# A change to a kernel

A Trainium2 kernel in Tile. Each change is traced through the code before it is run; then its result is given, and at the end why.

## The inputs

From the reference program:

~~~python
D_MODEL = 1024
BATCH = 1
SEQ = 512
DEPTH = 2
MLA_HEADS = 4
MLA_Q_LORA = 384
MLA_KV_LORA = 256
MLA_NOPE_DIM = 128
MLA_ROPE_DIM = 64
MLA_V_DIM = 128
MLA_WIDTH = MLA_HEADS * MLA_V_DIM
ROPE_THETA = 10000.0
Q_BLOCK = 128
MLSTM_HEADS = 4
MLSTM_HEAD_DIM = 64
MLSTM_WIDTH = MLSTM_HEADS * MLSTM_HEAD_DIM
MLSTM_CONV = 5
MLSTM_CHUNK = 64
FNET_GROUPS = 4
FNET_GROUP_DIM = 64
FNET_WIDTH = FNET_GROUPS * FNET_GROUP_DIM
MIX_WIDTH = MLA_WIDTH + MLSTM_WIDTH + FNET_WIDTH
IN_SPLITS = (MLA_Q_LORA, MLA_KV_LORA, MLA_ROPE_DIM, MLSTM_WIDTH, MLSTM_WIDTH, MLSTM_WIDTH, 4 * MLSTM_HEADS, FNET_WIDTH)
D_IN = MLA_Q_LORA + MLA_KV_LORA + MLA_ROPE_DIM + 3 * MLSTM_WIDTH + 4 * MLSTM_HEADS + FNET_WIDTH
D_FF = 2816
PLE_DIM = 256
EPS = 1e-6
kernel_name = 'hybrid_mla_mlstm_fnet_macaron_encoder'
~~~

The reference program's inputs, by name, type and shape:

~~~text
x: float32 [1, 512, 1024]
p: float32 [2, 1, 512, 256]
positions: int32 [1, 512]
ffn1_norm: float32 [2, 1024]
ffn1_w_gate: float32 [2, 1024, 2816]
ffn1_w_up: float32 [2, 1024, 2816]
ffn1_w_down: float32 [2, 2816, 1024]
mix_norm: float32 [2, 1024]
w_in: float32 [2, 1024, 1744]
mla_q_norm: float32 [2, 384]
mla_w_uq: float32 [2, 384, 768]
mla_kv_norm: float32 [2, 256]
mla_w_ukv: float32 [2, 256, 1024]
mlstm_conv_w: float32 [2, 5, 256]
mlstm_conv_b: float32 [2, 256]
mlstm_w_q: float32 [2, 4, 64, 64]
mlstm_w_k: float32 [2, 4, 64, 64]
mlstm_i_bias: float32 [2, 2, 4]
mlstm_f_bias: float32 [2, 2, 4]
mlstm_head_norm: float32 [2, 256]
mlstm_skip: float32 [2, 256]
fnet_w: float32 [2, 4, 64, 64]
fnet_b: float32 [2, 256]
w_out: float32 [2, 1024, 1024]
ffn2_norm: float32 [2, 1024]
ffn2_w_gate: float32 [2, 1024, 2816]
ffn2_w_up: float32 [2, 1024, 2816]
ffn2_w_down: float32 [2, 2816, 1024]
ple_gate_norm: float32 [2, 1024]
ple_w_gate: float32 [2, 1024, 1024]
ple_w_proj: float32 [2, 256, 1024]
ple_post_norm: float32 [2, 1024]
final_norm: float32 [1024]
~~~

## The kernel

This version passes the check below. Parts that the changes do not touch are left out, as marked.

~~~python
import math
from contextlib import ExitStack
import numpy as np
import concourse.bass as bass
import concourse.tile as tile
from concourse import mybir
from concourse._compat import with_exitstack
F32 = mybir.dt.float32
F32R = mybir.dt.float32r
I32 = mybir.dt.int32
AF = mybir.ActivationFunctionType
ALU = mybir.AluOpType
AX = mybir.AxisListType
P = 128
L = 2
D = 1024
T = 512
NT = T // P
NK = D // P
DFF = 2816
NF = DFF // P
QL = 384
KVL = 256
NH = 4
PLE = 256
EPS = 1e-6
HALF = T // 2
LEAD = 5
NB = HALF + 2
CHUNK = 8 * P
MLA_SCALE = (128 + 64) ** -0.5
_G = {}
# ... lines 33 to 37 left out
GW = _off
NG = L * GW + 8
C_ID = 0
C_ID2 = C_ID + P
C_DFT = C_ID2 + 64
C_INV = C_DFT + 2 * P
C_SGN = C_INV + 1
C_N = C_SGN + 1
TWO_PI = 2.0 * math.pi
# ... lines 47 to 49 left out
CH = {}
_n = 0
def _chunks(name, count):
    global _n
    CH[name] = _n
    _n += count
_chunks("f1gu", 2 * NF)
_chunks("f1d", NF)
_chunks("inN", 3)
_chunks("inT", 10)
_chunks("inF", 2)
_chunks("small", 1)
_chunks("ukvv", 1)
_chunks("uqr", 2)
_chunks("ukq", NH)
_chunks("out", 8)
_chunks("f2gu", 2 * NF)
_chunks("f2d", NF)
_chunks("proj", 2)
_chunks("gate", 8)
NCH = _n
@with_exitstack
def trunk(ctx: ExitStack, tc, xT, pT, pos, W, gains, cst, dftc, out):
    nc = tc.nc
    pools = lambda name, bufs, **kw: ctx.enter_context(tc.tile_pool(name=name, bufs=bufs, **kw))
# ... lines 75 to 77 left out
    wp = pools("wp", 3)
    sp = pools("sp", 2)
    ps = pools("ps", 4, space=bass.MemoryType.PSUM)
    def bank(tag="ps"):
        return ps.tile([P, T], F32, tag=tag, name=tag)
    mm = nc.tensor.matmul
    V, S, G = nc.vector, nc.scalar, nc.gpsimd
    gv = cp.tile([P, NG], F32, name="gv")
    nc.gpsimd.dma_start(gv, gains)
    cs = cp.tile([P, C_N], F32, name="cs")
    ident = cs[:, C_ID:C_ID + P]
    ones = cp.tile([P, 1], F32, name="ones")
    V.memset(ones, 1.0)
    onesr = cp.tile([P, 1], F32R, name="onesr")
    S.copy(onesr, ones)
    ident2 = cp.tile([P, 64], F32R, name="ident2")
    def late_constants():
        S.copy(ident2, cs[:, C_ID2:C_ID2 + 64])
    def gcol(l, name, i=0):
        o, _ = _G[name]
        c = l * GW + o + i
        return gv[:, c:c + 1]
    def lo_of(lo, x, hi):
        V.tensor_tensor(lo, x, hi.bitcast(F32), op=ALU.subtract)
    def split(hi, lo, x):
        S.copy(hi, x)
        lo_of(lo, x, hi)
    ahead = {}
    def stream(l, c, width=CHUNK):
        if (l, c) in ahead:
            return ahead.pop((l, c))
        raw = wp.tile([P, width], F32, tag="wraw", name="wraw", bufs=2)
        nc.sync.dma_start(raw, W[l, c, :, 0:width])
        hi = wp.tile([P, width], F32R, tag="whi", name="whi")
        lo = wp.tile([P, width], F32R, tag="wlo", name="wlo")
        split(hi, lo, raw)
        return hi, lo
    def stream_pieces(l, c, n):
        raw = wp.tile([P, CHUNK], F32, tag="wraw", name="wraw", bufs=2)
        hi = wp.tile([P, CHUNK], F32R, tag="whi", name="whi")
        lo = wp.tile([P, CHUNK], F32R, tag="wlo", name="wlo")
        for i in range(n):
            b = slice(i * CHUNK // n, (i + 1) * CHUNK // n)
            nc.sync.dma_start(raw[:, b], W[l, c, :, b])
            split(hi[:, b], lo[:, b], raw[:, b])
            yield hi, lo
    def mm3(o, wh, wl, xh, xl, first, last):
        mm(o, wh, xh, start=first, stop=False)
        mm(o, wh, xl, start=False, stop=False)
        mm(o, wl, xh, start=False, stop=last)
    def rsqrt(y, v, n):
        s = sp.tile([P, n], I32, tag="rs_i", name="rs_i")
        V.tensor_single_scalar(s, v.bitcast(I32), 1, op=ALU.arith_shift_right)
        g = sp.tile([P, n], I32, tag="rs_g", name="rs_g")
        V.tensor_scalar(g, s, -1.0, 1597463007.0, op0=ALU.mult, op1=ALU.add)
        g = g.bitcast(F32)
        for i in range(3):
            a = sp.tile([P, n], F32, tag="rs_a", name="rs_a")
            V.scalar_tensor_tensor(a, g, -0.5, g, op0=ALU.mult, op1=ALU.mult)
            V.tensor_tensor(a, a, v, op=ALU.mult)
            t = y if i == 2 else sp.tile([P, n], F32, tag="rs_y", name="rs_y")
            V.scalar_tensor_tensor(t, a, 1.5, g, op0=ALU.add, op1=ALU.mult)
            g = t
    class Norm:
        def __init__(self, n):
            self.n, self.acc = n, None
        def add(self, x):
            if self.acc is None:
                self.acc = sp.tile([P, T], F32, tag="sqacc", name="sqacc")
                S.activation(self.acc, x, AF.Square)
            else:
                sq = sp.tile([P, T], F32, tag="sq", name="sq", bufs=1)
                S.activation(sq, x, AF.Square)
                V.tensor_tensor(self.acc, self.acc, sq, op=ALU.add)
        def tok(self, by=None):
            pt = bank("pm")
            for c in range(NT):
                mm(pt[:, c:c + 1], self.acc[:, c * P:(c + 1) * P], ones, start=True, stop=True)
            var = sp.tile([P, NT], F32, tag="var", name="var")
            r = sp.tile([P, NT], F32, tag="rtok", name="rtok", bufs=4)
            if by is None:
                V.tensor_scalar(var, pt[:, 0:NT], 1.0 / self.n, EPS, op0=ALU.mult, op1=ALU.add)
            else:
                V.scalar_tensor_tensor(var, pt[:, 0:NT], 1.0 / self.n, by, op0=ALU.mult, op1=ALU.mult)
                V.tensor_tensor(var, var, by, op=ALU.mult)
                V.tensor_scalar(var, var, EPS, None, op0=ALU.add)
            rsqrt(r, var, NT)
            if by is not None:
                V.tensor_tensor(r, r, by, op=ALU.mult)
            return r
        def wide(self, pool):
            def tile(tag, dt=F32):
                return pool.tile([P, T], dt, tag=tag, name=tag, bufs=1)
            hi, lo = tile("nhi", F32R), tile("nlo", F32R)
            split(hi, lo, self.acc)
            pt = bank("pm")
            mm(pt, onesr.to_broadcast([P, P]), hi, start=True, stop=False)
            mm(pt, onesr.to_broadcast([P, P]), lo, start=False, stop=True)
            v, a = tile("nv"), tile("na")
            V.tensor_scalar(v, pt, 1.0 / self.n, EPS, op0=ALU.mult, op1=ALU.add)
            rb = sp.tile([P, T], F32, tag="rbc", name="rbc", bufs=3)
            g = rb.bitcast(I32)
            V.tensor_single_scalar(a.bitcast(I32), v.bitcast(I32), 1, op=ALU.arith_shift_right)
            V.tensor_scalar(g, a.bitcast(I32), -1.0, 1597463007.0, op0=ALU.mult, op1=ALU.add)
            for _ in range(3):
                V.scalar_tensor_tensor(a, rb, -0.5, rb, op0=ALU.mult, op1=ALU.mult)
                V.tensor_tensor(a, a, v, op=ALU.mult)
                V.scalar_tensor_tensor(rb, a, 1.5, rb, op0=ALU.add, op1=ALU.mult)
            return rb
        def bc(self, r, scale=1.0):
            pb = bank("pm")
            for c in range(NT):
                nc.tensor.transpose(pb[:, c * P:(c + 1) * P], r[:, c:c + 1].to_broadcast([P, P]), ident)
            rb = sp.tile([P, T], F32, tag="rbc", name="rbc", bufs=3)
            S.activation(rb, pb, AF.Copy, scale=scale)
            return rb
    cosT = cp.tile([P, T], F32, name="cosT")
    sinT = cp.tile([P, T], F32, name="sinT")
    def rope_tables():
        def tile(tag, dt=F32, bufs=None):
            return sp.tile([P, T], dt, tag=tag, name="rope", bufs=bufs)
        pi = tile("sq", I32, 1)
        nc.scalar.dma_start(pi, pos)
        r = tile("rbc", bufs=3)
        V.tensor_copy(r, pi)
        V.tensor_scalar(r, r, cs[:, C_INV:C_INV + 1], None, op0=ALU.mult)
        k = tile("rbc", bufs=3)
        V.tensor_scalar(k, r, 1.0 / TWO_PI, None, op0=ALU.mult)
        big = 1.5 * 2.0 ** 23
        V.tensor_scalar(k, k, big, None, op0=ALU.add)
        V.tensor_scalar(k, k, -big, None, op0=ALU.add)
        k1 = tile("sqacc")
        big1 = 1.5 * 2.0 ** 34
        V.tensor_scalar(k1, k, big1, None, op0=ALU.add)
        V.tensor_scalar(k1, k1, -big1, None, op0=ALU.add)
        k0 = tile("sqacc")
        V.tensor_tensor(k0, k, k1, op=ALU.subtract)
        for m, cc in ((k1, _c1), (k0, _c1), (k1, _c2), (k0, _c2), (k, _c3)):
            V.scalar_tensor_tensor(r, m, -cc, r, op0=ALU.mult, op1=ALU.add)
        V.tensor_scalar(r, r, math.pi, -math.pi, op0=ALU.min, op1=ALU.max)
        sn = tile("sq", bufs=1)
        S.activation(sn, r, AF.Sin)
        S.activation(r, r, AF.Sin, scale=0.5)
        V.tensor_scalar(sinT, sn, cs[:, C_SGN:C_SGN + 1], None, op0=ALU.mult)
        V.tensor_tensor(r, r, r, op=ALU.mult)
        V.tensor_scalar(cosT, r, -2.0, 1.0, op0=ALU.mult, op1=ALU.add)
    h = hp.tile([P, NK, T], F32, name="h")
    class Stage:
        def __init__(self, g):
            self.g, self.norm = g, Norm(D)
            self.hi, self.lo = [None] * NK, [None] * NK
        def chunk(self, m, norm=True):
            xh = xp.tile([P, T], F32R, tag="xh", name="xh", bufs=NK)
            S.activation(xh, h[:, m], AF.Copy, scale=self.g(m))
            xl = xp.tile([P, T], F32R, tag="xl", name="xl", bufs=NK)
            V.scalar_tensor_tensor(xl, h[:, m], self.g(m), xh.bitcast(F32), op0=ALU.mult, op1=ALU.subtract)
            self.hi[m], self.lo[m] = xh, xl
            if norm:
                self.norm.add(h[:, m])
        def tok(self):
            self.rt = self.norm.tok()
        def bc(self):
            self.rb = self.norm.bc(self.rt)
    def blocks(o, hi, lo, st, base=0):
        for k in range(NK):
            b = slice((base + k) * P, (base + k + 1) * P)
            mm3(o, hi[:, b], lo[:, b], st.hi[k], st.lo[k], k == 0, k == NK - 1)
    def ffn(l, cgu, cd, st, nxt, first=False):
        with tc.tile_pool(name="ap", bufs=2) as ap:
            acts, todo = [], []
            ready = 3 if first else 0
            def gated(pg, pu):
                t = ap.tile([P, T], F32, tag="t", name="t")
                V.tensor_tensor(t, pg, st.rb, op=ALU.mult)
                S.activation(t, t, AF.Silu)
                a = ap.tile([P, T], F32, tag="a", name="a")
                V.tensor_tensor(a, pu, t, op=ALU.mult)
                ah = ap.tile([P, T], F32R, tag="ah", name="ah", bufs=NF)
                al = ap.tile([P, T], F32R, tag="al", name="al", bufs=NF)
                split(ah, al, a)
                acts.append((ah, al))
            for f in range(NF):
                ps2 = []
                for i in range(2):
                    wh, wl = stream(l, cgu + 2 * f + i)
                    ps2.append(bank("pm" if i else "ps"))
                    blocks(ps2[i], wh, wl, st)
                    if 2 * f + i == ready:
                        st.rb = st.norm.wide(ap)
                todo.append(ps2)
                if 2 * f + 1 > ready + 1:
                    for x in todo:
                        gated(*x)
                    todo = []
                if first and f == 3:
                    late_constants()
                    rope_tables()
            cur, at = None, -1
            for m in range(NK):
                py = bank("pm" if m % 2 else "ps")
                for f in range(NF):
                    b = m * NF + f
                    if b // 8 != at:
                        at = b // 8
                        cur = stream(l, cd + at)
                    c = slice((b % 8) * P, (b % 8 + 1) * P)
                    mm3(py, cur[0][:, c], cur[1][:, c], acts[f][0], acts[f][1], f == 0, f == NF - 1)
                y = ap.tile([P, T], F32, tag="t", name="t")
                V.tensor_tensor(y, py, st.rb, op=ALU.mult)
                V.scalar_tensor_tensor(h[:, m], y, 0.5, h[:, m], op0=ALU.mult, op1=ALU.add)
                nxt.chunk(m)
    def mix(l, st, nxt):
        with tc.tile_pool(name="mp", bufs=1) as mp, tc.manual_schedule(engines={mybir.EngineType.PE}):
            SLOTS = {"t2": 5, "tm": 3, "w1": 6, "sx": 4, "cx": 4, "m": 8, "hs": 2, "lat": 10}
            def t2(name, tag="t2", dt=F32):
                return mp.tile([P, T], dt, tag=tag, name=name, bufs=SLOTS[tag])
            def pair(name, tag):
                return t2(name + "h", tag, F32R), t2(name + "l", tag, F32R)
            def xpair():
                return (xp.tile([P, T], F32R, tag="xh", name="xh", bufs=NK),
                        xp.tile([P, T], F32R, tag="xl", name="xl", bufs=NK))
            def inT(i, tag="ps"):
                wh, wl = stream(l, CH["inT"] + i)
                pt = bank(tag)
                blocks(pt, wh, wl, st)
                return pt
            ys = [None] * NK
            def tokens(first, n, width, after=()):
                per = -(-NK // n)
                pns = [bank() for _ in range(NT)]
                for k in range(NK):
                    if k % per == 0:
                        wh, wl = stream(l, first + k // per, width * min(per, NK - k))
                    b = slice((k % per) * width, (k % per + 1) * width)
                    for c in range(NT):
                        ts = slice(c * P, (c + 1) * P)
                        xh, xl, pn = st.hi[k][:, ts], st.lo[k][:, ts], pns[c][:, 0:width]
                        mm(pn, xh, wh[:, b], start=k == 0, stop=False)
                        mm(pn, xh, wl[:, b], start=False, stop=False)
                        mm(pn, xl, wh[:, b], start=False, stop=k == NK - 1)
                    if k in after:
                        after[k]()
                return pns
            va = mp.tile([P, NT, NH, 65], F32, name="va")
            V.memset(va[:, :, :, 64:65], 1.0)
            g16 = mp.tile([P, NT, 16], F32, name="g16")
            o = l * GW + _G["ifb"][0]
            pns = tokens(CH["inN"], 3, 272, {3: st.tok, 6: st.bc})
            pmx = [inT(j, "pm") for j in range(2)]
            for c in range(NT):
                V.scalar_tensor_tensor(g16[:, c], pns[c][:, 256:272], st.rt[:, c:c + 1], gv[:, o:o + 16],
                                       op0=ALU.mult, op1=ALU.add)
                S.activation(va[:, c, :, 0:64], pns[c][:, 0:256].rearrange("p (h d) -> p h d", d=64), AF.Copy,
                             scale=st.rt[:, c:c + 1])
            f8 = g16[:, :, 8:16]
            na = mp.tile([P, NT, 8], F32, name="na")
# ... lines 334 to 336 left out
            gp = mp.tile([P, NT, 2, 2, 32], F32, name="gp")
# ... lines 338 to 342 left out
            def row(name):
                return t2(name, "w1")[0:64]
# ... lines 345 to 360 left out
            mprev = mp.tile([64, NT], F32, name="mprev")
# ... lines 362 to 366 left out
            blm = mp.tile([64, NT], F32, name="blm")
            V.tensor_tensor(blm[0:32], b3[0:32, :, P - 1], m3[0:32, :, P - 1], op=ALU.subtract)
            V.tensor_tensor(blm[32:64], b3[32:64, :, 0], m3[32:64, :, 0], op=ALU.subtract)
            dec = mp.tile([64, NT], F32, name="dec")
            V.tensor_tensor(dec, blm, mprev, op=ALU.add)
            S.activation(dec, dec, AF.Exp)
            rhl = mp.tile([P, T], F32R, name="rhl")
# ... lines 374 to 382 left out
            def latent_in(pt, nm, fs, tag):
                f = t2("lat", tag)
                S.copy(f, pt)
                nm.add(pt)
                fs.append(f)
            def latent_out(fs, rb, gname):
                out = []
                for j, f in enumerate(fs):
                    V.scalar_tensor_tensor(f, f, gcol(l, gname, j), rb, op0=ALU.mult, op1=ALU.mult)
                    out.append(pair("lat", "lat"))
                    split(*out[j], f)
                return out
            def halves_swapped(src):
                rot = t2("rot")
                for q in range(4):
                    S.copy(rot[32 * q:32 * q + 32], src[32 * (q ^ 1):32 * (q ^ 1) + 32])
                return rot
            def rope(src, rot):
                V.tensor_tensor(src, src, cosT, op=ALU.mult)
                V.tensor_tensor(rot, rot, sinT, op=ALU.mult)
                V.tensor_tensor(src, src, rot, op=ALU.add)
# ... lines 404 to 408 left out
            for n, z in ((1, qa), (2, qb)):
# ... lines 410 to 414 left out
                for a in range(n):
                    dst = mp.tile([P, NT, 2, 4], F32, name="col%d%d" % (n, a))
# ... lines 417 to 422 left out
            colN = mp.tile([P, NT, 2, 4], F32, name="colN")
# ... lines 424 to 430 left out
            decN = mp.tile([P, 4, NT], F32, name="decN")
# ... lines 432 to 493 left out
            warm = sp.tile([P, 1], F32, tag="mxs", name="warm", bufs=4)
            S.activation(warm, xc[1][:, 0:1], AF.Exp, scale=0.0)
            def gate_out(j):
                pt = inT(2 + j)
                s = t2("sg", "sx")
                V.tensor_tensor(s, pt, st.rb, op=ALU.mult)
                sg.append(s)
            Cst = [mp.tile([P, NT, 2, 65], F32, name="cst%d" % j) for j in range(2)]
            blk = mp.tile([P, 6, 2, 65], F32, name="blk")
            tis = mp.tile([P, 6, 2, 65], F32, name="tis")
# ... lines 504 to 536 left out
            def similar(hd):
                j, e = hd // 2, hd % 2
                er = slice(64 * e, 64 * e + 64)
                pS = pSs[hd] = bank("pm")
                for c in range(NT):
                    ts = slice(c * P, (c + 1) * P)
                    mm(pS[:, ts], kT[j][er, ts], qT[j][er, ts], start=True, stop=True)
            def decay(hd, d):
                pr = bank("ps")
                mm(pr, ident2[:, 32 * d + hd:32 * d + hd + 1].to_broadcast([P, P]), rhl, start=True, stop=True)
                E = t2("E", "tm")
# ... lines 548 to 556 left out
            def outputs(hd, d):
                j, e = hd // 2, hd % 2
                if d == 0:
                    hNs[hd] = mp.tile([P, 2, NT, 65], F32, tag="hN", name="hN", bufs=2)
# ... lines 561 to 572 left out
                den = sp.tile([P, 2, NT], F32, tag="den", name="den")
# ... lines 574 to 583 left out
            def spectral_weights():
                dh, dl = [], []
                for i in range(2):
                    raw = wp.tile([P, NT * NB], F32, tag="wraw", name="wraw", bufs=2)
                    nc.sync.dma_start(raw, dftc[i])
                    a = wp.tile([P, NT * NB], F32R, tag="whi", name="whi")
                    b = wp.tile([P, NT * NB], F32R, tag="wlo", name="wlo")
# ... lines 591 to 603 left out
            def over_time(j, i):
                pu = bank()
                for c in range(NT):
                    b = slice(c * NB, (c + 1) * NB)
                    zb = slice((c % 2) * 256 + j * P, (c % 2) * 256 + (j + 1) * P)
                    zh, zl = zs[c // 2]
                    mm3(pu[:, 0:NB], zh[:, zb], zl[:, zb], dh[i][:, b], dl[i][:, b], c == 0, c == NT - 1)
                uh, ul = pair("u", "t2" if i + j == 2 else "cx")
                split(uh[:, 0:NB], ul[:, 0:NB], pu[:, 0:NB])
                us[j, i] = uh, ul
            def over_features(j, i):
                mb = slice((2 * j + i) * P, (2 * j + i + 1) * P)
                uh, ul = us[j, i]
                pe = E2[j, i] = bank()
                mm3(pe[:, 0:NB], mhl[0][:, mb], mhl[1][:, mb], uh[:, 0:NB], ul[:, 0:NB], True, True)
            def mirrored(j):
                even, odd = E2[j, 0], E2[j, 1]
                os = t2("os")
                S.copy(os[:, 0:NB], odd[:, 0:NB])
                y = t2("yf")
                fb = gcol(l, "fb", j)
                V.scalar_tensor_tensor(y[:, 0:HALF + 1], even[:, 0:HALF + 1], fb, os[:, 0:HALF + 1],
                                       op0=ALU.add, op1=ALU.subtract)
                V.scalar_tensor_tensor(y[:, T - 1:HALF:-1], even[:, 1:HALF], fb, os[:, 1:HALF],
                                       op0=ALU.add, op1=ALU.add)
                ys[6 + j] = pair("y", "cx")
                split(*ys[6 + j], y)
            def head_norm():
                ssq = sp.tile([P, 4 * NT], F32, tag="ssq", name="ssq")
# ... lines 633 to 638 left out
                rr = sp.tile([P, 4 * NT], F32, tag="rr", name="rr")
# ... lines 640 to 644 left out
            def gated_out(j):
                pt = bank("pm")
                for c in range(NT):
                    nc.tensor.transpose(pt[:, c * P:(c + 1) * P], hs[j][:, c * P:(c + 1) * P], ident)
                y = t2("ym", "tm")
                V.scalar_tensor_tensor(y, pt, gcol(l, "hn", j), xc[j], op0=ALU.mult, op1=ALU.add)
                V.tensor_tensor(y, y, sg[j], op=ALU.mult)
                ys[4 + j] = pair("y", "sx")
                split(*ys[4 + j], y)
            def up(wh, wl, base, src):
                pt = bank()
                for j in range(len(src)):
                    b = slice((base + j) * P, (base + j + 1) * P)
                    mm3(pt, wh[:, b], wl[:, b], src[j][0], src[j][1], j == 0, j == len(src) - 1)
                return pt
            kqs, qr, vs, probs, turned, pys = [], [], [], {}, {}, {}
            def ups(hd):
                wh, wl = stream(l, CH["ukq"] + hd, 640)
                k, q = xpair(), xpair()
                split(*k, up(wh, wl, 0, ck))
                split(*q, up(wh, wl, 2, cq))
                kqs.append((k, q))
            def rotary(i):
                wh, wl = stream(l, CH["uqr"] + i, 384)
                pt = up(wh, wl, 0, cq)
                f = t2("f")
                S.copy(f, pt)
                return f, halves_swapped(pt)
            def rotated(f, rot):
                rope(f, rot)
                for e in range(2):
                    q = t2("qr", "w1", F32R)
                    src = f[64 * e:64 * e + 64]
                    S.copy(q[0:64], src)
                    lo_of(q[64:128], src, q[0:64])
                    qr.append(q)
            def value(c):
                pt = bank()
                ts = slice(c * P, (c + 1) * P)
                for j in range(2):
                    b = slice(j * T, (j + 1) * T)
                    mm3(pt, ck[j][0][:, ts], ck[j][1][:, ts], vw[0][:, b], vw[1][:, b], j == 0, j == 1)
                v = xpair()
                split(*v, pt)
                vs.append(v)
            def score(hd, c):
# ... lines 691 to 696 left out
                mx = sp.tile([P, 1], F32, tag="mxs", name="mxs", bufs=4)
                V.tensor_reduce(mx, pS, axis=AX.X, op=ALU.max, negate=True)
                pr = t2("prob", "m")
                sm = sp.tile([P, 1], F32, tag="sms", name="sms", bufs=4)
# ... lines 701 to 707 left out
            def turn(hd, kt):
                pt = bank()
                for c in range(NT):
                    nc.tensor.transpose(pt[:, c * P:(c + 1) * P], probs[hd, c][:, kt * P:(kt + 1) * P], ident)
                turned[hd, kt] = pair("p", "t2")
                split(*turned[hd, kt], pt)
            def apply(hd, kt):
                if kt == 0:
                    pys[hd] = bank()
                b = slice(hd * P, (hd + 1) * P)
                mm3(pys[hd], vs[kt][0][:, b], vs[kt][1][:, b], *turned[hd, kt], kt == 0, kt == NT - 1)
                if kt == NT - 1:
                    ys[hd] = pair("y", ("hs", "tm", "lat", "lat")[hd])
                    split(*ys[hd], pys[hd])
            def output(m, ks, po=None):
                if po is None:
                    po = bank("pm" if m % 2 else "ps")
                    wos[m] = stream(l, CH["out"] + m)
                wh, wl = wos[m]
                for k in ks:
                    b = slice(k * P, (k + 1) * P)
                    mm3(po, wh[:, b], wl[:, b], ys[k][0], ys[k][1], k == 6, k == 3)
                if k == 3:
                    V.tensor_tensor(h[:, m], h[:, m], po, op=ALU.add)
                    nxt.chunk(m)
                return po
# ... lines 734 to 812 left out
    def ple(l, st, nxt):
        with tc.tile_pool(name="pp", bufs=2) as pp:
            raw = wp.tile([P, 2 * T], F32, tag="wraw", name="wraw", bufs=2)
            nc.sync.dma_start(raw, pT[l])
            ph = wp.tile([P, 2 * T], F32R, tag="whi", name="whi")
            pl = wp.tile([P, 2 * T], F32R, tag="wlo", name="wlo")
# ... lines 819 to 822 left out
            for m in range(NK):
# ... lines 824 to 833 left out
                e = pp.tile([P, T], F32, tag="e", name="e", bufs=NK)
# ... lines 835 to 837 left out
            def gate(i, pg, ts):
                t = pp.tile([P, T], F32, tag="t", name="t")[:, ts]
                V.tensor_tensor(t, pg, st.rb[:, ts], op=ALU.mult)
                S.activation(t, t, AF.Sigmoid)
                V.tensor_tensor(t, t, es[i][:, ts], op=ALU.mult)
                V.tensor_tensor(h[:, i, ts], h[:, i, ts], t, op=ALU.add)
            def post(r):
                rb = nm.bc(r)
                for i in range(NK):
                    V.scalar_tensor_tensor(es[i], es[i], gcol(l, "post", i), rb, op0=ALU.mult, op1=ALU.mult)
# ... lines 848 to 861 left out
            def fg(m):
                return gv[:, L * GW + m:L * GW + m + 1]
# ... lines 864 to 866 left out
            def final_tok(b):
                pt = bank("pm")
                for c in range(NT // 2):
                    cs2 = slice(c * P, (c + 1) * P)
                    mm(pt[:, c:c + 1], accs[b][:, cs2], ones, start=True, stop=False)
                    for i, sq in enumerate(sqs[b]):
                        mm(pt[:, c:c + 1], sq[:, cs2], ones, start=False, stop=i == 1)
                var = sp.tile([P, NT], F32, tag="var", name="var")[:, 0:NT // 2]
                V.tensor_scalar(var, pt[:, 0:NT // 2], 1.0 / D, EPS, op0=ALU.mult, op1=ALU.add)
                r = sp.tile([P, NT], F32, tag="rtok", name="rtok", bufs=4)
                rsqrt(r[:, 0:NT // 2], var, NT // 2)
                rs.append(r)
            def final_out(b):
                pb = bank("pm")
                for c in range(NT // 2):
                    nc.tensor.transpose(pb[:, c * P:(c + 1) * P], rs[b][:, c:c + 1].to_broadcast([P, P]), ident)
                pb = pb[:, 0:T // 2]
                for i, (m, n) in enumerate(((0, 4), (4, 7), (7, 8))):
                    x = h[:, m:n, half[b]]
                    if n < NK:
                        V.tensor_tensor(x, x, pb.unsqueeze(1).to_broadcast([P, n - m, T // 2]), op=ALU.mult)
                    else:
                        V.scalar_tensor_tensor(x[:, 0], x[:, 0], fg(m), pb, op0=ALU.mult, op1=ALU.mult)
                    (nc.scalar if i % 2 else nc.sync).dma_start(out[:, m:n, half[b]], x)
            for b in range(2):
                pgs = []
                acc = pp.tile([P, T // 2], F32, tag="acc", name="acc")
                accs.append(acc)
                for m in range(NK):
                    if b == 0:
                        raw = pp.tile([P, CHUNK], F32, tag="gr", name="gr", bufs=3)
                        nc.sync.dma_start(raw, W[l, CH["gate"] + m])
                        gw.append((pp.tile([P, CHUNK], F32R, tag="gh", name="gh", bufs=NK),
                                   pp.tile([P, CHUNK], F32R, tag="gl", name="gl", bufs=NK)))
# ... lines 901 to 914 left out
                    for i in ((), (), (0, 1, 2), (m,))[min(m, 3)]:
                        gate(i, pgs[i], half[b])
                        sq = acc if i == 0 else pp.tile([P, T // 2], F32, tag="sq", name="sq")
# ... lines 918 to 926 left out
    def stage(l, name):
        return Stage(lambda m: gcol(l, name, m))
    st = stage(0, "ffn1")
    c = CH["f1gu"]
    pieces = stream_pieces(0, c, 4)
    for m in range(NK):
        nc.scalar.dma_start(h[:, m], xT[:, m])
        st.chunk(m, norm=False)
        if m < 4:
            ahead[0, c] = next(pieces)
        if m in (3, 5):
            ahead[0, c + m // 2] = stream(0, c + m // 2)
    nc.scalar.dma_start(cs, cst)
    for m in range(NK):
        st.norm.add(h[:, m])
    for l in range(L):
        s_mix, s_f2, s_pl = stage(l, "mix"), stage(l, "ffn2"), stage(l, "pleg")
        ffn(l, CH["f1gu"], CH["f1d"], st, s_mix, l == 0)
        mix(l, s_mix, s_f2)
        ffn(l, CH["f2gu"], CH["f2d"], s_f2, s_pl)
        st = stage(l + 1, "ffn1") if l + 1 < L else None
        ple(l, s_pl, st and st.chunk)
def _lhs(w):
    k, m = w.shape
    return w.reshape(k // P, P, m // P, P).transpose(2, 1, 0, 3).reshape(m // P, P, k)
def _rhs(w):
    k, n = w.shape
    return w.reshape(k // P, P, n).transpose(1, 0, 2).reshape(P, -1)
def _cols(v):
    return v.reshape(-1, P).T
def _pack(a):
    W = np.zeros((L, NCH, P, CHUNK), np.float32)
    gains = np.zeros((P, NG), np.float32)
    for l in range(L):
        def put(name, i, blk):
            W[l, CH[name] + i, :, :blk.shape[1]] = blk
        for n in ("1", "2"):
            g, u = _lhs(a[f"ffn{n}_w_gate"][l]), _lhs(a[f"ffn{n}_w_up"][l])
            for f in range(NF):
                put(f"f{n}gu", 2 * f, g[f])
                put(f"f{n}gu", 2 * f + 1, u[f])
            d = _lhs(a[f"ffn{n}_w_down"][l]).reshape(NK, P, NF, P).transpose(1, 0, 2, 3).reshape(P, NF, CHUNK)
            for f in range(NF):
                put(f"f{n}d", f, d[:, f])
        w = a["w_in"][l]
        o = np.cumsum([0, QL, KVL, 64, 256, 256, 256, 16, 256])
        cq, ckv, kr, mx, mv, mo, mif, fin = (w[:, o[i]:o[i + 1]] for i in range(8))
        r = _rhs(np.concatenate([mv, mif], 1))
        put("inN", 0, r[:, 0:816])
        put("inN", 1, r[:, 816:1632])
        put("inN", 2, r[:, 1632:])
        tiles = _lhs(np.concatenate([mx, mo, ckv, kr, kr, cq], 1))
        for i in range(10):
            put("inT", i, tiles[i])
        r = _rhs(fin)
        put("inF", 0, r[:, :CHUNK])
        put("inF", 1, r[:, CHUNK:])
        w = a["mla_w_uq"][l].reshape(QL, NH, 192)
        w = np.concatenate([w[:, :, 128:].reshape(QL, 256), w[:, :, :128].reshape(QL, 512)], 1)
        t = _lhs(w)
        put("uqr", 0, t[0])
        put("uqr", 1, t[1])
        w = a["mla_w_ukv"][l].reshape(KVL, NH, 256)
        tk = _lhs(w[:, :, :128].reshape(KVL, 512))
        for hd in range(NH):
            put("ukq", hd, np.concatenate([tk[hd], t[2 + hd]], 1))
        put("ukvv", 0, _rhs(w[:, :, 128:].reshape(KVL, 512)))
        for i, n in enumerate(("mlstm_w_q", "mlstm_w_k", "fnet_w")):
            for hd in range(NH):
                e = 64 * (hd % 2)
                c = (2 * i + hd // 2) * P + e
                W[l, CH["small"], e:e + 64, c:c + 64] = a[n][l][hd]
        t = _lhs(a["w_out"][l])
        for m in range(NK):
            put("out", m, t[m])
        t = _lhs(a["ple_w_proj"][l])
        for i in range(2):
            put("proj", i, np.concatenate(list(t[4 * i:4 * i + 4]), 1))
        t = _lhs(a["ple_w_gate"][l])
        for m in range(NK):
            put("gate", m, t[m])
        for n, v in (("ffn1", a["ffn1_norm"][l]), ("mix", a["mix_norm"][l]), ("ffn2", a["ffn2_norm"][l]),
                     ("pleg", a["ple_gate_norm"][l]), ("post", a["ple_post_norm"][l]), ("qn", a["mla_q_norm"][l]),
# ... lines 1010 to 1019 left out
def _constants():
    cst = np.zeros((P, C_N), np.float64)
    cst[:, C_ID:C_ID + P] = np.eye(P)
    cst[:, C_ID2:C_ID2 + 64] = np.tile(np.eye(64), (2, 1))
# ... lines 1024 to 1036 left out
def kernel(**inputs):
# ... lines 1038 to 1041 left out
    W, gains = _pack(a)
# ... lines 1043 to 1051 left out
    args = [nc.dram_tensor(f"in_{n}", v.shape, mybir.dt.from_np(v.dtype), kind="ExternalInput").ap()
            for n, v in arrays.items()]
    args.append(nc.dram_tensor("out_0", (P, NK, T), F32, kind="ExternalOutput").ap())
# ... lines 1055 to 1060 left out
~~~

## The check

Each version is built for the chip and then run in the instruction-level simulator with its race detector on. The run must end, and the outputs must be finite and agree with the reference within bounds. A version can fail by a data race, a semaphore race, a deadlock, NaN or inf, wrong values, a read of memory that it has not written, or a refusal by the build. The simulator fills memory that was never written with NaN and refuses most reads of bytes that still belong to an earlier tile. Tile gives a tile its slot at its first write; tiles of one tag take their slots in the order in which the code first writes them, while other ready work may be reordered; a deadlock over slots is found when the kernel is built.

## Change 1, to the kernel above

~~~diff
--- before.py
+++ after.py
@@ -26,6 +26,11 @@
 EPS = 1e-6
 HALF = T // 2
 LEAD = 5
+H = T // 2
+PLAIN = 4
+GROUPS = (5, 5, 4, 4, 4)
+NA = max(GROUPS) + 1
+QD = 6
 NB = HALF + 2
 CHUNK = 8 * P
 MLA_SCALE = (128 + 64) ** -0.5
@@ -165,15 +170,13 @@
             if by is not None:
                 V.tensor_tensor(r, r, by, op=ALU.mult)
             return r
-        def wide(self, pool):
-            def tile(tag, dt=F32):
-                return pool.tile([P, T], dt, tag=tag, name=tag, bufs=1)
+        def wide(self, tile):
             hi, lo = tile("nhi", F32R), tile("nlo", F32R)
             split(hi, lo, self.acc)
             pt = bank("pm")
             mm(pt, onesr.to_broadcast([P, P]), hi, start=True, stop=False)
             mm(pt, onesr.to_broadcast([P, P]), lo, start=False, stop=True)
-            v, a = tile("nv"), tile("na")
+            v, a = tile("nv", F32), tile("na", F32)
             V.tensor_scalar(v, pt, 1.0 / self.n, EPS, op0=ALU.mult, op1=ALU.add)
             rb = sp.tile([P, T], F32, tag="rbc", name="rbc", bufs=3)
             g = rb.bitcast(I32)
@@ -243,49 +246,267 @@
             b = slice((base + k) * P, (base + k + 1) * P)
             mm3(o, hi[:, b], lo[:, b], st.hi[k], st.lo[k], k == 0, k == NK - 1)
     def ffn(l, cgu, cd, st, nxt, first=False):
-        with tc.tile_pool(name="ap", bufs=2) as ap:
-            acts, todo = [], []
+        with tc.tile_pool(name="ap", bufs=1) as ap, tc.manual_schedule():
+            items, clock = [], [0.0]
+            def item(us, run, tasks=()):
+                items.append((clock[0], run, tasks))
+                clock[0] += us
+            def tile(tag, bufs, shape, dt=F32):
+                return ap.tile([P] + shape, dt, tag=tag, name=tag, bufs=bufs)
+            def qd(name="qd", dt=F32):
+                return tile("qd", QD, [T], dt)
+            def qa():
+                return tile("qa", 4, [T])
+            def pw():
+                return tile("pw", 6, [2, T], F32R)
+            acts = {}
+            def act(f):
+                if f not in acts:
+                    acts[f] = tile("ah", NA, [T], F32R), tile("al", NA, [T], F32R)
+                return acts[f]
+            def chunk_tasks(w, c, halves=False):
+                if (l, c) in ahead:
+                    w["hl"] = ahead.pop((l, c))
+                    return []
+                def dma():
+                    w["raw"] = wp.tile([P, CHUNK], F32, tag="wraw", name="wraw", bufs=2)
+                    nc.sync.dma_start(w["raw"], W[l, c])
+                def prep():
+                    hi = wp.tile([P, CHUNK], F32R, tag="whi", name="whi")
+                    lo = wp.tile([P, CHUNK], F32R, tag="wlo", name="wlo")
+                    for i in range(1 + halves):
+                        b = slice(i * CHUNK // (1 + halves), (i + 1) * CHUNK // (1 + halves))
+                        S.copy(hi[:, b], w["raw"][:, b])
+                    lo_of(lo, w["raw"], hi)
+                    w["hl"] = hi, lo
+                return [(12.0, dma), (7.0, prep)]
+            todo = []
             ready = 3 if first else 0
-            def gated(pg, pu):
-                t = ap.tile([P, T], F32, tag="t", name="t")
+            Th, Tl = [], []
+            def gated(f, pg, pu):
+                t = qa()
                 V.tensor_tensor(t, pg, st.rb, op=ALU.mult)
                 S.activation(t, t, AF.Silu)
-                a = ap.tile([P, T], F32, tag="a", name="a")
-                V.tensor_tensor(a, pu, t, op=ALU.mult)
-                ah = ap.tile([P, T], F32R, tag="ah", name="ah", bufs=NF)
-                al = ap.tile([P, T], F32R, tag="al", name="al", bufs=NF)
-                split(ah, al, a)
-                acts.append((ah, al))
-            for f in range(NF):
-                ps2 = []
+                V.tensor_tensor(t, pu, t, op=ALU.mult)
+                split(*act(f), t)
+            def combined(i):
+                xg = tile("pw", 6, [2, T])
+                for j in range(2):
+                    S.activation(xg[:, j], h[:, i + 4 * j], AF.Copy, scale=st.g(i + 4 * j))
+                t = tile("pw", 6, [4, H])
+                (b11, b12), (b21, b22) = ((xg[:, j, 0:H], xg[:, j, H:T]) for j in range(2))
+                G.tensor_tensor(t[:, 0], b11, b12, op=ALU.subtract)
+                G.tensor_tensor(t[:, 1], b22, b12, op=ALU.subtract)
+                V.scalar_tensor_tensor(t[:, 2], t[:, 0], -1.0, b22, op0=ALU.mult, op1=ALU.subtract)
+                V.scalar_tensor_tensor(t[:, 3], t[:, 2], -1.0, b21, op0=ALU.mult, op1=ALU.subtract)
+                hi, lo = tile("th", 4, [4, H], F32R), tile("tl", 4, [4, H], F32R)
+                split(hi, lo, t)
+                Th.append(hi)
+                Tl.append(lo)
+            def plain(f, i, w):
+                def run():
+                    if i == 0:
+                        todo.append((f, bank("ps"), bank("pm")))
+                    blocks(todo[-1][1 + i], *w["hl"], st)
+                    n = 2 * f + i
+                    if n == ready:
+                        st.rb = st.norm.wide(qd)
+                    if n > ready + 1 and i:
+                        for x in todo:
+                            gated(*x)
+                        todo.clear()
+                    if n > 2 * PLAIN - 5:
+                        combined(n - 2 * PLAIN + 4)
+                return run
+            for f in range(PLAIN):
                 for i in range(2):
-                    wh, wl = stream(l, cgu + 2 * f + i)
-                    ps2.append(bank("pm" if i else "ps"))
-                    blocks(ps2[i], wh, wl, st)
-                    if 2 * f + i == ready:
-                        st.rb = st.norm.wide(ap)
-                todo.append(ps2)
-                if 2 * f + 1 > ready + 1:
-                    for x in todo:
-                        gated(*x)
-                    todo = []
-                if first and f == 3:
-                    late_constants()
-                    rope_tables()
-            cur, at = None, -1
-            for m in range(NK):
-                py = bank("pm" if m % 2 else "ps")
-                for f in range(NF):
-                    b = m * NF + f
-                    if b // 8 != at:
-                        at = b // 8
-                        cur = stream(l, cd + at)
-                    c = slice((b % 8) * P, (b % 8 + 1) * P)
-                    mm3(py, cur[0][:, c], cur[1][:, c], acts[f][0], acts[f][1], f == 0, f == NF - 1)
-                y = ap.tile([P, T], F32, tag="t", name="t")
-                V.tensor_tensor(y, py, st.rb, op=ALU.mult)
+                    w = {}
+                    tasks = chunk_tasks(w, cgu + 2 * f + i)
+                    item(5.6, plain(f, i, w), tasks)
+            U = {}
+            def parts(u, src):
+                p = U[u]["w", src] = pw()
+                S.copy(p[:, 0], U[u][src])
+                lo_of(p[:, 1], U[u][src], p[:, 0])
+            def load(u, name, half, add=None):
+                up = W[l, cgu + 2 * u + 1]
+                gate = W[l, cgu + 2 * u]
+                def dma():
+                    U[u][name] = qd()
+                    nc.sync.dma_start(U[u][name], up[:, half * T:(half + 1) * T])
+                def acc():
+                    nc.gpsimd.dma_start(U[u][name], up[:, T:2 * T] if add == "A22" else gate[:, 0:T],
+                                        accum_op=ALU.add)
+                return [(24.0, dma), (17.0, acc)] if add else [(17.0, dma)]
+            def sums(u):
+                d = U[u]
+                raw = d["gate"]["raw"]
+                d["S2"] = qa()
+                V.tensor_tensor(d["S2"], raw[:, 0:T], d["S1"], op=ALU.add)
+                d["S4"] = qa()
+                V.tensor_tensor(d["S4"], raw[:, T:2 * T], d["S2"], op=ALU.add)
+            def right(name):
+                if name in ("B11", "B21", "B22"):
+                    k0, c = {"B11": (0, 0), "B21": (4, 0), "B22": (4, H)}[name]
+                    return [(st.hi[k0 + i][:, c:c + H], st.lo[k0 + i][:, c:c + H]) for i in range(4)]
+                j = ("T1", "T3", "T2", "T4").index(name)
+                return [(Th[i][:, j], Tl[i][:, j]) for i in range(4)]
+            def product(u, o, wh, wl, name, first):
+                for i, (bh, bl) in enumerate(right(name)):
+                    b = slice(i * P, (i + 1) * P)
+                    for j, (x, y) in enumerate(((wh, bh), (wh, bl), (wl, bh))):
+                        mm(U[u][o], x[:, b], y, start=first and i + j == 0, stop=i == 3 and j == 2,
+                           skip_group_check=not first)
+            def small(tag):
+                return tile(tag, 2, [H])
+            h1, h2 = slice(0, H), slice(H, T)
+            def finish(u):
+                d = U[u]
+                S.activation(d["g2"], d["g2"], AF.Silu)
+                G.tensor_tensor(d["g2"], d["g2"], d["c22"], op=ALU.mult)
+            def finish2(u):
+                d = U.pop(u)
+                ah, al = act(u)
+                split(ah[:, h2], al[:, h2], d["g2"])
+            def p1(u, after=None):
+                U[u] = {"gate": {}}
+                def run():
+                    d = U[u]
+                    d["B"] = bank("ps")[:, 0:H]
+                    hi, lo = d["gate"]["hl"]
+                    product(u, "B", hi[:, 0:T], lo[:, 0:T], "B11", True)
+                    d["g1"] = small("g1")
+                    S.copy(d["g1"], d["B"])
+                    if after is not None:
+                        finish(after)
+                return run, chunk_tasks(U[u]["gate"], cgu + 2 * u, True)
+            def p5(u, after=None):
+                def run():
+                    d = U[u]
+                    d["E"] = bank("ps")[:, 0:H]
+                    p = d["w", "S1"]
+                    product(u, "E", p[:, 0], p[:, 1], "T1", True)
+                    if after is not None:
+                        finish2(after)
+                def prep():
+                    parts(u, "S1")
+                    sums(u)
+                return run, load(u, "S1", 0, "A22") + [(7.0, prep)]
+            def p2(u):
+                def run():
+                    d = U[u]
+                    d["A"] = bank("pm")[:, 0:H]
+                    hi, lo = d["gate"]["hl"]
+                    product(u, "A", hi[:, T:2 * T], lo[:, T:2 * T], "B21", True)
+                    V.tensor_tensor(d["g1"], d["g1"], d["A"], op=ALU.add)
+                    G.tensor_tensor(d["g1"], d["g1"], st.rb[:, h1], op=ALU.mult)
+                return run, []
+            def p6(u):
+                def run():
+                    d = U[u]
+                    p = d["w", "S2"]
+                    product(u, "B", p[:, 0], p[:, 1], "T2", False)
+                    d["g2"] = small("g2")
+                    S.copy(d["g2"], d["B"])
+                return run, [(7.0, lambda: parts(u, "S2"))]
+            def p7(u):
+                def run():
+                    d = U[u]
+                    p = d["w", "S3"]
+                    product(u, "B", p[:, 0], p[:, 1], "T3", False)
+                    d["c22"] = small("c22")
+                    S.copy(d["c22"], d["B"])
+                    V.scalar_tensor_tensor(d["c22"], d["E"], -1.0, d["c22"], op0=ALU.mult, op1=ALU.subtract)
+                return run, load(u, "S3", 0, "A11") + [(7.0, lambda: parts(u, "S3"))]
+            def p4(u):
+                def run():
+                    d = U[u]
+                    p = d["w", "A22"]
+                    product(u, "B", p[:, 0], p[:, 1], "T4", False)
+                    V.scalar_tensor_tensor(d["g1"], d["B"], -1.0, d["g1"], op0=ALU.mult, op1=ALU.mult)
+                    ah, al = act(u)
+                    split(ah[:, h1], al[:, h1], d["g1"])
+                return run, load(u, "A22", 1) + [(7.0, lambda: parts(u, "A22"))]
+            def p3(u, nxt_u):
+                def run():
+                    d = U[u]
+                    p = d["w", "S4"]
+                    product(u, "E", p[:, 0], p[:, 1], "B22", False)
+                    V.tensor_tensor(d["g2"], d["g2"], d["E"], op=ALU.add)
+                    G.tensor_tensor(d["g2"], d["g2"], st.rb[:, h2], op=ALU.mult)
+                    if nxt_u is not None:
+                        S.activation(U[nxt_u]["g1"], U[nxt_u]["g1"], AF.Silu)
+                return run, [(7.0, lambda: parts(u, "S4"))]
+            pys = {}
+            def flush(m, last):
+                y = qa()
+                V.tensor_tensor(y, pys.pop(m), st.rb, op=ALU.mult)
                 V.scalar_tensor_tensor(h[:, m], y, 0.5, h[:, m], op0=ALU.mult, op1=ALU.add)
-                nxt.chunk(m)
+                if last:
+                    nxt.chunk(m)
+            def down(f0, nf, pieces, last):
+                ws = {}
+                for m, a, b in pieces:
+                    tasks, new = [], []
+                    for j in range((m * nf + a) // 8, (m * nf + b - 1) // 8 + 1):
+                        if j not in ws:
+                            ws[j] = {}
+                            tasks += chunk_tasks(ws[j], cd + f0 + j)
+                    def run(m=m, a=a, b=b):
+                        if a == 0:
+                            pys[m] = bank("pm" if m % 2 or last and m < 4 else "ps")
+                        for i in range(a, b):
+                            hi, lo = ws[(m * nf + i) // 8]["hl"]
+                            c = slice((m * nf + i) % 8 * P, ((m * nf + i) % 8 + 1) * P)
+                            mm3(pys[m], hi[:, c], lo[:, c], *acts[f0 + i], i == 0, i == nf - 1)
+                        if b == nf:
+                            flush(m, last)
+                    yield 0.7 * (b - a), run, tasks
+            def put(us, rt):
+                item(us, *rt)
+            SL = 1.434
+            put(SL, p1(PLAIN))
+            put(SL, p5(PLAIN))
+            put(SL, p2(PLAIN))
+            item(0.0, lambda: S.activation(U[PLAIN]["g1"], U[PLAIN]["g1"], AF.Silu))
+            g, f0 = 0, 0
+            for u in range(PLAIN, NF - 1):
+                prev = u - 1 if u > PLAIN else None
+                put(SL, p6(u))
+                put(SL, p1(u + 1, prev))
+                put(SL, p7(u))
+                put(SL, p5(u + 1, prev))
+                put(SL, p4(u))
+                put(SL, p2(u + 1))
+                put(SL, p3(u, u + 1))
+                if u == f0 + GROUPS[g]:
+                    for x in down(f0, GROUPS[g], [(m, 0, GROUPS[g]) for m in range(NK)], False):
+                        item(*x)
+                    if first and g == 0:
+                        item(0.0, late_constants)
+                        item(0.0, rope_tables)
+                    f0 += GROUPS[g]
+                    g += 1
+            u, n = NF - 1, GROUPS[g]
+            order = [(0, 0, 2), (1, 0, 2), (2, 0, 3), (3, 0, 3), (0, 2, 4), (1, 2, 4), (2, 3, 4), (3, 3, 4)]
+            ds = list(down(f0, n, order + [(m, 0, n) for m in range(4, NK)], True))
+            put(SL, p6(u))
+            item(*ds[0])
+            item(0.0, lambda: finish(u - 1))
+            put(SL, p7(u))
+            item(*ds[1])
+            item(0.0, lambda: finish2(u - 1))
+            put(SL, p4(u))
+            put(SL, p3(u, None))
+            item(0.0, lambda: (finish(u), finish2(u)))
+            for x in ds[2:]:
+                item(*x)
+            tasks = sorted(((t0 - lead, i, fn) for i, (t0, _, ts) in enumerate(items) for lead, fn in ts),
+                           key=lambda x: x[:2])
+            for t0, run, _ in items:
+                while tasks and tasks[0][0] <= t0:
+                    tasks.pop(0)[2]()
+                run()
     def mix(l, st, nxt):
         with tc.tile_pool(name="mp", bufs=1) as mp, tc.manual_schedule(engines={mybir.EngineType.PE}):
             SLOTS = {"t2": 5, "tm": 3, "w1": 6, "sx": 4, "cx": 4, "m": 8, "hs": 2, "lat": 10}
@@ -965,9 +1186,13 @@
             for f in range(NF):
                 put(f"f{n}gu", 2 * f, g[f])
                 put(f"f{n}gu", 2 * f + 1, u[f])
-            d = _lhs(a[f"ffn{n}_w_down"][l]).reshape(NK, P, NF, P).transpose(1, 0, 2, 3).reshape(P, NF, CHUNK)
-            for f in range(NF):
-                put(f"f{n}d", f, d[:, f])
+            d = _lhs(a[f"ffn{n}_w_down"][l]).reshape(NK, P, NF, P).transpose(1, 0, 2, 3)
+            f0 = 0
+            for nf in GROUPS:
+                blk = d[:, :, f0:f0 + nf].reshape(P, nf, CHUNK)
+                for i in range(nf):
+                    put(f"f{n}d", f0 + i, blk[:, i])
+                f0 += nf
         w = a["w_in"][l]
         o = np.cumsum([0, QL, KVL, 64, 256, 256, 256, 16, 256])
         cq, ckv, kr, mx, mv, mo, mif, fin = (w[:, o[i]:o[i + 1]] for i in range(8))
~~~

### Trace

1. Hunks in order.
   - Constants: `H=256`, `PLAIN=4`, `GROUPS=(5,5,4,4,4)` (sum 22), `NA=6`, `QD=6`.
   - `wide` takes a tile factory instead of a pool.
   - `ffn`: `manual_schedule()`, timed items and tasks, four plain blocks, then a seven-product 2x2 scheme for f=4..21. Tags qd 6, qa 4, pw 6, ah/al 6, th/tl 4, g1/g2/c22 2; banks ps and pm; accumulating DMAs; `down` in five groups.
   - `_pack`: down weights packed per group.

2. Are the signs of the seven products right? Let A11, A12 be the gate halves and A21, A22 the up halves. `t0 = b11-b12`, `t1 = b22-b12`, `t2 = -t0-b22`, `t3 = -t2-b21`; `right` maps T1,T3,T2,T4 to 0..3. The weights are S1=A21+A22, S2=A11+S1, S3=A21+A11, S4=A12+S2. This is Winograd's form on the matrix with its gate row negated.
   - `B` after p1 and p6 is A11·B11 + S2·t2, and `g2` copies it.
   - `E` is S1·t0 + S4·B22. The B22 coefficient in B+E is -S2+S4 = A12. For B12, S2-S1 = A11. For B11, A11-S2+S1 = 0. So g2 is the gate's second half.
   - `B` after p7 is B11(A11-S2) + B12(S2-S3) + B22(S3-S2) = -S1·B11 + A22·B12 - A22·B22. `c22 = -E-B`, with E=S1(B11-B12), leaves (S1-A22)B12 + A22·B22 = A21·B12 + A22·B22. Correct.
   - p4 adds A22·t3, where t3 = B11-B12+B22-B21, giving -(A21·B11 + A22·B21). `-1.0` flips it. Correct.

3. Does each product read the right columns? `_lhs` puts k-chunk i at columns i*128, so `hi[:, 0:T]` holds chunks 0..3 and T:2T holds 4..7. `k0` is 0 or 4 and the column offset is 0 or H, matching B11, B21, B22.

4. PSUM written bits: p1 starts on its bank with `start=first and i + j == 0`; p6, p7 and p4 go on with start=False. E starts in p5 and goes on in p3, in a bank of its own. The Trainium skill's PSUM page says bits stay set until the next `first_mm` over that bank, and a synchronised read in mid group is allowed. No other group shares either bank, as each tile is one whole bank.

5. Bank counts in issue order. Plain, first=True: f=0,1,2 hold ps and pm, and `wide` at n=3 takes a pm: four at most before n=5 gates all three. In the products, B(u), E(u), B(u+1), E(u+1) are four ps; B(u) ends in p4(u), E(u) in p3(u), both before B(u+2). During a middle `down`, B(u+1), E(u+1) and one or two even-m banks fit, since slots come from a free pool. In the last group, m=0..3 take four pm while A(21) was last read in p2(21). m=5 comes after `flush(0)`.

6. Could a task take a slot whose last reader is issued later? Items repeat at offsets p6 0, p1 1.434, p7 2.868, p5 4.302, p4 5.736, p2 7.17, p3 8.604, period 10.038.
   - pw: weights due within 7 of an item. At offset 0 these are p6, p7, p5, p4: 4; at 2.868: p7, p5, p4, p3: 4; at 4.302: 4. At t=39.2 `combined(3)` needs two, while the first S1 split is due at 39.234, just after. Six suffice.
   - qd: S1 lives 17, S3 17, A22 10, so at most 2+2+1=5. `wide` takes four at n=3 (16.8), before the first S1 load at 22.2.
   - qa: S4(u), S4(u+1), S2(u+1) are three, and one temporary from `flush` or `gated` is the fourth. The first sums fall at 39.234, after item 39.2.

7. wraw and whi. A gate raw lives from t1-12 to the sums at t1-4.1 in steady state. For nf=5 down starting at D, raws live D-12..-7, -8.5..-3.5, -1.5..3.5, 2..7, 9..14: two at most. The next gate raw starts at D+17.4. whi: chunks are prepared at D-7, -3.5, 3.5, 7, 14; gate(u+1) leaves at p2, D-2.868. Before item D+3.5 chunks 0,1,2 are live; before D+14 chunks 2,3,4. Three fit. For the last group, with p6 at X, chunk 2 is prepared before X+10.636 with 0 and 1 live; chunk 3 comes at about X+15.54, after chunk 0's last use at X+14.136.

8. ah/al: u=5 ends with acts 0..4 full and act 5 half written, six tiles. u=10: 5..10. u=14: 10..14. u=18: 14..18. The last holds 18..21. Is act 4 complete before its down? `p5(6, 4)` runs `finish2(4)` in iteration 5, before the group. In the tail, ds0 and ds1 read 18 and 19; `finish2(u - 1)` fills 20 before ds2, and (0,2,4) follows `finish2(u)` for 21.

9. Small tiles: g1(u) dies in p4(u), after g1(u+1) is made: two. g2(u) dies in finish2 in iteration u+1: two. c22(u) dies in finish there, before p7(u+1). `U.pop` comes after the S4 split and all reads. `U[nxt_u]["g1"]` was written in p1 and scaled in p2 before p3 applies Silu.

10. Start: `ahead` holds c, c+1, c+2, three whi slots. Chunk 3 is prepared at 9.8, before item 11.2, after items 0 and 1. No early slot is needed.

11. Operand rules: `c22` copies B to SBUF before combining with E, so each VectorE instruction has one PSUM tensor. Every `G.tensor_tensor` has SBUF operands. The accumulating DMA goes out on `nc.gpsimd`, as the Trainium skill's DMA page requires; it rewrites the tile of the sync DMA, a dependency Tile tracks. Its other operand is input DRAM, never written.

12. Who reads h and xh when `down` changes h early? `combined` reads h at n=4..7, before any flush; B11, B21, B22 come from saved `st.hi/lo`. `nxt.chunk` runs only with `last`, after p3(21), when the eight xh slots have had their last reads. Each flush adds its group's share, and scaling by rb and 0.5 is linear.

13. `rope_tables` in issue order: rbc holds st.rb, r, k, three of three; pi has been read before sn takes sq; k1 and k0 use two sqacc after the norm is done. It precedes mix.

14. Space. ap: 12288+8192+24576+12288+12288+16384+16384+6144 = 108544 bytes, against 106496 before. h 16384, xh/xl 32768, wp 32768, large sp tags 12288, cp about 7000, small sp about 1000: about 210750 against about 212,800. The omitted gain widths and tags leave some doubt.

15. `_pack`: d is [P, NK, NF, P]; slicing nf and reshaping gives block m*nf+i, exactly the index in `down`, at chunk cd+f0+j. Correct.

16. No fault found. The riskiest new access is the reuse of rotating slots under a fixed order; the task loop `while tasks and tasks[0][0] <= t0` and the counts in 6 and 7 close it. Remaining doubt: SBUF margin, possible unseen callers of `wide`, and the error bound. The forecast is a pass.

Verdict before the run: it passes the check (chance of passing: 80 in 100).

### Result

The version passed the check. It also gave the right result on a Trainium2 chip.

## Why change 1 passed

A near version read memory that it had not written, or went out of bounds:

~~~text
RuntimeError: Attempt to read data for sbuf tensor ah_3658 (id: 505) accessed memory that's potentially conflicting with
  - ah_2496 (line 255, id: 355)
~~~

From that version to this one:

~~~diff
--- before.py
+++ after.py
@@ -489,5 +489,5 @@
                     g += 1
             u, n = NF - 1, GROUPS[g]
-            order = [(m, 0, n - 1) for m in range(4)] + [(m, n - 1, n) for m in range(4)]
+            order = [(0, 0, 2), (1, 0, 2), (2, 0, 3), (3, 0, 3), (0, 2, 4), (1, 2, 4), (2, 3, 4), (3, 3, 4)]
             ds = list(down(f0, n, order + [(m, 0, n) for m in range(4, NK)], True))
             put(SL, p6(u))
~~~

The weakest place is the tail, where `down` pieces are interleaved with the last products before activation tile 20 is complete. `p4(20)` writes only its columns `h1`. Its columns `h2` come from `finish2(u - 1)` with u=21, and that item is issued after `item(*ds[1])`. In this version `ds[0]` and `ds[1]` are (0, 0, 2) and (1, 0, 2). With `f0` = 18 they read only tiles 18 and 19, both complete by iteration 20. Tile 20 is first read by (2, 0, 3), and tile 21 by (0, 2, 4). Both lie in `ds[2:]`, after `finish2(u)`.

In the near version the first piece is (0, 0, 3). It multiplies by all T columns of tiles 18, 19 and 20 while half of tile 20 is unwritten. The tag `ah` has `NA` = 6 slots, so those bytes still belong to an earlier `ah` tile. The message says just that: a read for `ah_3658` conflicts with `ah_2496`. These are likely tiles 20 and 14, since the message gives no activation index.

The deciding rule comes from the code and the message. A half-written tile may be read over all its columns only after its second half is issued, because Tile orders a read only against writes that stand before it.

The trace in hindsight. The forecast was right. Step 8 decided it: "ds0 and ds1 read 18 and 19; `finish2(u - 1)` fills 20 before ds2". This is the exact line on which the near version fails. One figure is false: step 14 gives wp 32768 bytes, but the left-in `spectral_weights` makes tiles of [P, NT * NB] = 1032 floats under the tags `wraw`, `whi` and `wlo`, and a tag's slots take the size of its largest tile, so the eight slots take 8 * 4128 = 33024 bytes. The sum is then about 211000, still below about 212,800. Recounted and confirmed: 108544 against 106496 bytes in step 14, the chunk times X+10.636 and X+14.136 in step 7, and the six `ah` tiles at u=5 and u=10. Step 14 leaned on left-out gain widths and tags, and the pass settles that space fits. It also settles the error bound and the worry about unseen callers of `wide`. Step 16 ranked slot reuse as the main risk; the near run shows that the issue order of the tail pieces was as delicate.

To carry over. When a change writes a tile in two halves at different items and interleaves its consumers by hand, list for each consuming piece the tiles it reads and find the item that writes the last half of each before it, above all in the tail outside the steady loop.
